# A change to a kernel

A Trainium2 kernel in raw Bass. Each change is traced through the code before it is run; then its result is given, and at the end why.

## The inputs

From the reference program:

~~~python
D_MODEL = 1024
BATCH = 1
SEQ = 1024
DEPTH = 1
DEC_BATCH = 8
DEC_SEQ = 8
PAST_LEN = 8192
PAGE_SIZE = 128
W_LRU = D_MODEL
LRU_BLOCKS = 8
LRU_BW = W_LRU // LRU_BLOCKS
CONV_W = 4
RG_C = 8.0
GLA_HEADS = 4
GLA_DK = (D_MODEL // 2) // GLA_HEADS
GLA_DV = D_MODEL // GLA_HEADS
GATE_RANK = 16
GATE_NORM = 16.0
CHUNK = 64
IN_SIZES = [W_LRU, W_LRU, GLA_HEADS * GLA_DK, GLA_HEADS * GLA_DK,
            GLA_HEADS * GLA_DV, GLA_HEADS * GLA_DV, GATE_RANK, 2 * D_MODEL]
N_IN = sum(IN_SIZES)
IN_SPLITS = [int(s) for s in np.cumsum(IN_SIZES)[:-1]]
EPS = 1e-6
kernel_name = "hawk_gla_parallel_gated_step"
_drawn_inputs = setup_inputs
def setup_inputs(seed: int = 0) -> dict:
    key = jax.random.key(seed)
    ks = jax.random.split(key, 24)
    nrm = lambda k_, shape, s: jax.random.normal(k_, shape, jnp.float32) * s
    u = jax.random.uniform(ks[9], (DEPTH, W_LRU), jnp.float32, 0.9, 0.999)
    s = u ** (1.0 / RG_C)
    lam = jnp.log(s) - jnp.log1p(-s)
    return {
        "x_prompt": nrm(ks[0], (BATCH, SEQ, D_MODEL), 1.0),
        "x_sample": nrm(ks[1], (DEC_BATCH, DEC_SEQ, D_MODEL), 1.0),
        "state_lru_h": nrm(ks[2], (DEPTH, DEC_BATCH, W_LRU), 0.5),
        "state_lru_conv": nrm(ks[3], (DEPTH, DEC_BATCH, CONV_W - 1, W_LRU), 1.0),
        "state_gla": nrm(ks[4], (DEPTH, DEC_BATCH, GLA_HEADS, GLA_DK, GLA_DV), 0.5),
        "norm_g": 1.0 + nrm(ks[5], (DEPTH, D_MODEL), 0.01),
        "w_in": nrm(ks[6], (DEPTH, D_MODEL, N_IN), D_MODEL ** -0.5),
        "conv_w": nrm(ks[7], (DEPTH, CONV_W, W_LRU), CONV_W ** -0.5),
        "conv_b": nrm(ks[8], (DEPTH, W_LRU), 0.01),
        "w_r": nrm(ks[10], (DEPTH, LRU_BLOCKS, LRU_BW, LRU_BW), LRU_BW ** -0.5),
        "b_r": nrm(ks[11], (DEPTH, W_LRU), 0.01),
        "w_i": nrm(ks[12], (DEPTH, LRU_BLOCKS, LRU_BW, LRU_BW), LRU_BW ** -0.5),
        "b_i": nrm(ks[13], (DEPTH, W_LRU), 0.01),
        "lam": lam,
        "w_a2": nrm(ks[14], (DEPTH, GATE_RANK, GLA_HEADS * GLA_DK), GATE_RANK ** -0.5),
        "b_a": nrm(ks[15], (DEPTH, GLA_HEADS * GLA_DK), 0.01),
        "gla_norm_g": 1.0 + nrm(ks[16], (DEPTH, GLA_HEADS * GLA_DV), 0.01),
        "w_lru_o": nrm(ks[17], (DEPTH, W_LRU, D_MODEL), W_LRU ** -0.5),
        "w_gla_o": nrm(ks[18], (DEPTH, GLA_HEADS * GLA_DV, D_MODEL), (GLA_HEADS * GLA_DV) ** -0.5),
        "b_merge": nrm(ks[19], (DEPTH, 2 * D_MODEL), 0.01),
        "w_out": nrm(ks[20], (DEPTH, D_MODEL, D_MODEL), D_MODEL ** -0.5),
        "final_norm_g": 1.0 + nrm(ks[21], (D_MODEL,), 0.01),
    }
def setup_inputs(seed=0):
    import zlib
    import numpy as np
    out = dict(_drawn_inputs(seed))
    spreads = {}
    factors = {'norm_g': 3.746,
     'b_r': 38.698,
     'b_i': 26.418,
     'b_a': 24.294,
     'gla_norm_g': 46.607,
     'b_merge': 28.717,
     'final_norm_g': 30.141,
     'conv_b': 3.263}
    for name, (base, spread) in spreads.items():
        noise = np.random.default_rng([zlib.crc32(name.encode()), seed]).standard_normal(out[name].shape)
        drawn = base * np.exp(spread * noise) if base else spread * noise
        out[name] = __import__('jax').numpy.asarray(drawn.astype(out[name].dtype))
    for name, factor in factors.items():
        out[name] = (out[name] * factor).astype(out[name].dtype)
    return out
~~~

## The kernel

This version passes the check below. Parts that the changes do not touch are left out, as marked.

~~~python
import concourse.bass as bass
from concourse import mybir
from contextlib import ExitStack
F32 = mybir.dt.float32
F32R = mybir.dt.float32r
BF16 = mybir.dt.bfloat16
U32 = mybir.dt.uint32
U16 = mybir.dt.uint16
ALU = mybir.AluOpType
ACT = mybir.ActivationFunctionType
P = 128
D = 1024
KT = D // P
SEQ = 1024
NSEQ, SLEN = 8, 8
STOK = NSEQ * SLEN
SGRP = 32
NTOK = SEQ + STOK
PIECE = 364
PIECES = 3
TOK = PIECE * PIECES
CONV = 4
HIST = CONV - 1
HEADS = 4
# ... lines 25 to 32 left out
PAIRS = NCHUNK // 2
# ... lines 34 to 45 left out
V_BR, V_BI, V_BMA, V_BMB, V_C, V_NC = range(6)
N_LRU, N_GA = 0, 2 * KT
# ... lines 48 to 54 stand in the diff
KH = KT // 2
FORMS = ("A11", "S2", "S1", "S3", "A12", "A22", "S4")
NF = len(FORMS)
SUMS = ("S1", "S2", "S3", "S4")
# ... lines 59 to 64 stand in the diff
REGION = (1, 2, 3, 0)
T_LO = (T2, T1, T3, T4)
HI_AT = (0, 0, 0, 1)
T_SUMS = 8
OFORMS = ("S2", "S1", "S3", "A11", "A22", "S4", "A12")
OPAIRS = NCHUNK // 2
# ... lines 71 to 78 left out
ONE = 1
STARTS_AT_ONE = ("wa2_lo", "wo_lo", "bank_ok0", "bank_ok1", "r_tanh", "i_tanh", "zg_silu", "x_tail", "i_done", "z_silu", "hz_ok",
                 "st0_out", "st_out", "og0_ok", "og1_ok", "merged0", "merged1", "gb_tanh0", "gb_tanh1", "c_full", "c_act", "c_dve", "hz_out")
WIN = 32
# ... lines 83 to 99 left out
def build(nc, t, out):
    ctx = ExitStack()
    with ctx:
        base = -(-nc.sbuf_base // 32) * 32
        def at(name, shape, dt, offset):
            return nc.alloc_sbuf_tensor_at(name, shape, dt, offset=base + offset)
        TILE = TOK * 4
        SLOT = -(-TILE // 32) * 32
        o_xn = 0
# ... lines 109 to 113 left out
        xn = at("xn", [P, 2, KT, TOK], F32R, o_xn)
        raw = at("raw", [P, 2, KT, P], F32, o_raw)
        whi = at("whi", [P, 2, KT, P], F32R, o_hi)
        wlo = at("wlo", [P, 2, KT, P], F32R, o_lo)
        keep = at("keep", [P, KT, TOK], F32, o_keep)
# ... lines 119 to 130 left out
        o_glaconst = a[0]
# ... lines 132 to 172 left out
        act_s = at("act_s", [P, KT, 2, TOK], F32R, o_work)[:, :, :, :].rearrange("p k r n -> p r k n")
# ... lines 174 to 181 left out
        cblk = [at("cblk0", [P, 4, HT], F32, o_keep + HALF), at("cblk1", [P, 4, HT], F32, o_keep)]
        raw2 = at("raw2", [P, 2, KT, P], F32, o_keep + 3 * HALF)
        raws = (raw, raw2)
# ... lines 185 to 190 stand in the diff
        w[0] = o_work
        qb = work("qb", [P, TOK], F32, TILE)
        kb = work("kb", [P, TOK], F32, TILE)
# ... lines 194 to 215 left out
        act_h = at("act_h", [P, KT, 2, TOK], F32R, o_xn)[:, :, :, :].rearrange("p k r n -> p r k n")
        hzs = at("hzs", [P, KT, 2, TOK], F32, o_xn)
# ... lines 218 to 222 left out
        o_yt0 = o_wos + 8 * KH * HD * 4
        woraw = at("woraw", [P, D], F32, o_yt0)
        assert o_yt0 + D * 4 <= nc.sbuf_usable_end - base
# ... lines 226 to 231 stand in the diff
        fng = at("fng", [P, D], F32, o_glaconst)
        ys = at("ys", [STOK, D], F32, o_glaconst + D * 4)
        w[0] = o_xn + 6 * KH * HD * 4
# ... lines 235 to 238 left out
        ps = ctx.enter_context(nc.psum_tensor("ps", [P, 8, 512], F32))
        bankA, bankB = 0, 3
# ... lines 241 to 246 left out
        def slot3(b):
            return ps[:, b:b + PIECES, 0:PIECE]
        def p3(ap):
            return ap.rearrange("p (a b) -> p a b", a=PIECES)
        gates = {"a": nc.dram_tensor("gate_a", (KT, P, TOK), F32, kind="Internal").ap(),
                 "b": nc.dram_tensor("gate_b", (KT, P, TOK), F32, kind="Internal").ap()}
        hz_dram = nc.dram_tensor("branch_a_in", (KT, P, TOK), F32, kind="Internal").ap()
# ... lines 254 to 259 stand in the diff
            return tf[:, REGION[form], HI_AT[form] ^ low]
# ... lines 261 to 277 stand in the diff
            return ctx.enter_context(nc.semaphore(name))
        s = {n: sem(n) for n in (
# ... lines 280 to 286 left out
            "t_sum", "t_hi", "t_lo", "w_sum", "f_hi", "fa_lo", "fs_lo", "prod", "c_sum", "c_gate", "c_out0", "c_out1",
            "passed",
            "alo_in", "alo_hi", "alo_lo", "alo_mm", "alo_first", "alo_ok", "wa2_in", "wa2_hi", "wa2_lo", "att_zero", "c_full", "c_act", "c_dve",
# ... lines 290 to 301 stand in the diff
        bank_ok = [s["bank_ok0"], s["bank_ok1"]]
        gb_tanh = [s["gb_tanh0"], s["gb_tanh1"]]
        mal_in = [s["mal_in0"], s["mal_in1"]]
# ... lines 305 to 324 left out
        w_lo_v = t["w_lru_o"][0].rearrange("(k p) n -> p k n", p=P)
        w_go_v = t["w_gla_o"][0].rearrange("(k p) n -> p k n", p=P)
# ... lines 327 to 330 left out
            return ap.rearrange("p (i w n h m) -> p i w n h m", i=PAIRS, w=2, h=2, m=m)[:, :, w, :, 1, :]
# ... lines 332 to 338 stand in the diff
        def x_ready(tile):
# ... lines 340 to 360 left out
        def x_load(sp, tile):
            src, r0, nr = x_rows[tile]
# ... lines 363 to 375 left out
        def _(sp):
# ... lines 377 to 400 left out
            def load(n, slot, src):
                sp.wait_ge(s["lo_ok"], n - 1)
                sp.sem_inc(s["passed"], 1)
                sp.dma_start(raw[:, slot], src).then_inc(s_raw[slot], 16)
# ... lines 405 to 477 left out
            with sp.Fori(1, HEADS) as h:
# ... lines 479 to 512 stand in the diff
                    sp.wait_ge(merged[j], i + ONE + 1)
                    sp.dma_start(mal[:, j, 0:NTOK], gates["a"][2 * i + (j + 2)][:, 0:NTOK]).then_inc(mal_in[j], 16)
# ... lines 515 to 543 left out
        def _(pool):
# ... lines 545 to 554 left out
            def lo(i, c):
                pool.wait_ge(s["hi_ok"], 2 * i + (c + 1))
                pool.tensor_tensor(wlo[:, c % 2], raw[:, c % 2], whi[:, c % 2].bitcast(F32), ALU.subtract).then_inc(s["lo_ok"], 1)
# ... lines 558 to 589 left out
            def form_lo(f):
                pool.wait_ge(s["f_hi"], f + 1)
                pool.tensor_tensor(wlo[form_slot(f)], weights_of(f), whi[form_slot(f)].bitcast(F32), ALU.subtract).then_inc(s["fa_lo"], 1)
# ... lines 593 to 599 stand in the diff
                q, o = pair_of(f)
                if q is not None and OFORMS[o] in O_ALO:
                    pool.wait_ge(s["o_hi"], f + 1)
                    pool.tensor_tensor(wlo[out_slot(f)], merged_block(q, OFORMS[o]), whi[out_slot(f)].bitcast(F32),
                                       ALU.subtract).then_inc(s["oa_lo"], 1)
        @block.tensor
        def _(pe):
            def split_product(dst, wh, wl, mh, ml, first, last):
# ... lines 608 to 618 stand in the diff
                for j in range(PIECES):
                    ins = piece(c, b, mov, j)
                ins.then_inc(s["job_done"], 1)
# ... lines 622 to 712 left out
            def product(f):
                p, o = divmod(f, NF)
                banks, form, base, first = PRODUCT[o]
                name = FORMS[o]
                if name in PLAIN:
# ... lines 718 to 733 stand in the diff
                    if p > 0:
                        pe.wait_ge(s["c_sum"], 5 * (p - 1) + C_SUM["C12"])
                elif o == 3:
                    pe.wait_ge(s["c_sum"], 5 * p + C_SUM["U2"])
                elif o == 4:
                    pe.wait_ge(s["c_gate"], 5 * p + C_GATE["P1"])
                elif o == 5:
# ... lines 741 to 756 stand in the diff
                        ins = pe.matmul(dst, wl, mh, start=False, stop=(k == KH - 1), skip_group_check=True)
                ins.then_inc(s["prod"], 1)
            for f in range(NF * NP):
                product(f)
            pe.wait_ge(s["c_sum"], 5 * (NP - 1) + C_SUM["C21"])
# ... lines 762 to 767 left out
            for h in range(HEADS):
# ... lines 769 to 775 left out
                def diagonal(n):
                    def emit(b):
                        for c in range(4):
                            for g in range(QUADS):
                                cols = slice((4 * n + c) * P + g * WIN, (4 * n + c) * P + (g + 1) * WIN)
# ... lines 781 to 966 left out
            pe.wait_ge(gb_tanh[0], 1 + ONE)
            for k in range(KT):
                pe.wait_ge(s["act_lo"], k + 1)
                for j in range(PIECES):
                    ins = piece(N_YB, bankA, act_s, j, (k,))
# ... lines 972 to 989 stand in the diff
            piece(N_END - 1, bankB, act_h, 2).then_inc(s["job_done"], 1)
            def out_product(q, o):
# ... lines 992 to 997 left out
                dst = ps[:, out_bank(q, "YZYXYZX"[o]), :]
# ... lines 999 to 1009 stand in the diff
                    pe.wait_ge(s["y_step"], 8 * q + Y_STEP["e12"])
                elif o == 3 and q == 0:
# ... lines 1012 to 1022 left out
                form = (T2, T1, T3, None, T4, None, None)[o]
                block_n = (None, None, None, B11, None, B22, B21)[o]
                start, stop = o in (0, 1, 3), True
                for k in range(KH):
                    wh, wl = whi[out_slot(f)][:, k, :], wlo[out_slot(f)][:, k, :]
                    if form is not None:
                        mh, ml = wf[:, form, 0, k, :], wf[:, form, 1, k, :]
                    else:
                        mh, ml = wb[:, block_n, 0, k, :], wb[:, block_n, 1, k, :]
# ... lines 1032 to 1035 left out
            def sample_block(f, b, mov, start):
                dst = ps[:, b, :]
                for k in range(KH):
                    pe.matmul(dst, whi[out_slot(f)][:, k, :], mov[:, 0, k, :], start=start and k == 0, stop=False, skip_group_check=True)
# ... lines 1040 to 1046 stand in the diff
                pe.wait_ge(s["ys_mm"], 2)
                sample_block(SAMPLE_AT + 1, bankB + 1, wb[:, B22], False)
# ... lines 1049 to 1056 left out
        def _(act):
            def hi(i, c):
                act.wait_ge(s_raw[c % 2], 16 * i + 16 * (c // 2 + 1))
                if not isinstance(i, int) or c >= 2:
                    act.wait_ge(s["job_done"], 2 * i + (c - 1))
                act.activation(whi[:, c % 2], raw[:, c % 2], ACT.Copy).then_inc(s["hi_ok"], 1)
# ... lines 1063 to 1161 left out
            def gate_a(i, b):
                act.wait_ge(s["job_done"], N_GA + i + 1)
                act.activation(p3(gtile[i][:, :]), slot3(b), ACT.Tanh, scale=0.5, bias=dvec[:, i, V_BMA:V_BMA + 1]).then_inc(s["ga_done"], 1)
            def t_hi(form):
                act.activation(t_form(form, 0), t_src(form), ACT.Copy).then_inc(s["t_hi"], 1)
            def form_hi(f):
                p, o = divmod(f, NF)
# ... lines 1169 to 1178 stand in the diff
            def alo_first(j):
                act.wait_ge(s["alo_mm"], j + 1)
# ... lines 1181 to 1209 left out
                act.activation(tile, tile, ACT.Tanh, scale=0.5, bias=dvec[:, i + block // 2, col:col + 1]).then_inc(s["c_gate"], 1)
# ... lines 1211 to 1376 left out
            act_head(HEADS - 1, True)
            act.wait_ge(s["og0_ok"], HEADS + ONE)
            act.wait_ge(s["og1_ok"], HEADS + ONE)
# ... lines 1380 to 1411 stand in the diff
                               wf32[:, :, 1, bass.ds(i, 1), :].rearrange("p f o n -> p f (o n)"), ACT.Copy).then_inc(s["wo_hi"], 1)
            with act.Fori(0, KT // 2 - 1) as i:
                w_out_hi(i)
                for j in range(2):
                    act.wait_ge(s["job_done"], 2 * i + (N_YA + j + 1))
                    hi(i, N_YA + j + 2)
            w_out_hi(KT // 2 - 1)
            def out_hi(f):
# ... lines 1420 to 1424 left out
                if q is None:
                    src = keep[:, o * KH:(o + 1) * KH, SEQ:NTOK]
# ... lines 1427 to 1494 left out
        def _(dve):
# ... lines 1496 to 1613 left out
                dve.tensor_tensor(dst, xn[:, 0, ks, cols].bitcast(F32), xn[:, 1, ks, cols].bitcast(F32), ALU.add).then_inc(s["t_sum"], 1)
            def t_sum(form, left, right, after):
                dve.wait_ge(s["t_sum"], after)
                dve.tensor_tensor(t_src(form), left, right, ALU.subtract).then_inc(s["t_sum"], 1)
# ... lines 1618 to 1647 left out
                dve.tensor_tensor(act_s[:, 1, i, :], keep[:, i, :], act_s[:, 0, i, :].bitcast(F32), ALU.subtract).then_inc(s["act_lo"], 1)
# ... lines 1649 to 1662 left out
            def alo_rest(j):
                cols = slice(j * PIECE, (j + 1) * PIECE)
                dve.wait_ge(s["alo_first"], j + 1)
                dve.tensor_tensor(alo[A2:2 * A2, cols], ps[0:A2, bankA + j, 0:PIECE], alo[0:A2, cols].bitcast(F32),
                                  ALU.subtract).then_inc(s["alo_ok"], 1)
            def t_lo(form, n):
                dve.wait_ge(s["t_hi"], n)
                dve.tensor_tensor(t_form(form, 1), t_src(form), t_form(form, 0).bitcast(F32), ALU.subtract).then_inc(s["t_lo"], 1)
# ... lines 1671 to 1677 stand in the diff
                        dve.wait_ge(s["fs_lo"], 4 * p)
                    ins = dve.tensor_tensor(sum_bank("S1"), block_of(p, "A21"), block_of(p, "A22"), ALU.add)
                elif name == "S2":
                    dve.wait_ge(s["w_sum"], n)
                    ins = dve.tensor_tensor(sum_bank("S2"), sum_bank("S1"), block_of(p, "A11"), ALU.subtract)
                elif name == "S3":
                    dve.wait_ge(s["fs_lo"], 4 * p + 2)
                    ins = dve.tensor_tensor(sum_bank("S3"), block_of(p, "A11"), block_of(p, "A21"), ALU.subtract)
                else:
                    dve.wait_ge(s["fs_lo"], 4 * p + 3)
                    ins = dve.tensor_tensor(sum_bank("S4"), block_of(p, "A12"), sum_bank("S2"), ALU.subtract)
                ins.then_inc(s["w_sum"], 1)
            def form_lo(f):
                dve.wait_ge(s["f_hi"], f + 1)
                dve.tensor_tensor(wlo[form_slot(f)], weights_of(f), whi[form_slot(f)].bitcast(F32), ALU.subtract).then_inc(s["fs_lo"], 1)
# ... lines 1693 to 1716 left out
                        dve.tensor_tensor(block(p - 1, 1), acc["Z"][0], halves2(u2[:, :]), ALU.add).then_inc(s["c_sum"], 1)
# ... lines 1718 to 1728 left out
                    dve.tensor_tensor(halves2(u2[:, :]), acc["Y"][0], halves2(t1[:, :]), ALU.add).then_inc(s["c_sum"], 1)
# ... lines 1730 to 1734 left out
                    dve.tensor_tensor(halves2(u3[:, :]), acc["Y"][0], halves2(t1[:, :]), ALU.add).then_inc(s["c_sum"], 1)
                    dve.wait_ge(s["c_sum"], 5 * p + C_SUM["U3"])
                    dve.tensor_tensor(block(p, 3), acc["Z"][0], halves2(u3[:, :]), ALU.add).then_inc(s["c_sum"], 1)
# ... lines 1738 to 1744 left out
                    dve.tensor_tensor(block(p, 2), acc["Y"][0], halves2(t1[:, :]), ALU.add).then_inc(s["c_sum"], 1)
# ... lines 1746 to 1928 left out
            dve_head(HEADS - 1, True)
            dve.wait_ge(s["st_out"], 16 * HEADS + ONE)
# ... lines 1931 to 1962 stand in the diff
                dve.wait_ge(s["wo_in"], 48 * i + 48)
                dve.tensor_tensor(row(T1, 1), woraw[:, HD:D], woraw[:, 0:HD], ALU.subtract).then_inc(s["wo_sum"], 1)
                dve.tensor_tensor(row(T3, 1), row(T4, 1), woraw[:, HD:D], ALU.subtract).then_inc(s["wo_sum"], 1)
# ... lines 1966 to 1968 left out
                dve.tensor_tensor(row(T4, 1), row(T4, 0), row(T2, 1), ALU.subtract).then_inc(s["wo_sum"], 1)
            def w_out_lo(i):
                low = wf[:, :, 1, bass.ds(i, 1), :].rearrange("p f o n -> p f (o n)")
# ... lines 1972 to 1982 stand in the diff
            def merge_last(j, done):
                cols = columns(j)
                tile, part = keep[:, KT - 1, cols], mal[:, 1, cols]
# ... lines 1986 to 1992 stand in the diff
                    if q > 0:
                        dve.wait_ge(s["o_lo"], 4 * (q - 1) + O_LO["S3"])
                    ins = dve.tensor_tensor(sum_bank("S1"), merged_block(q, "A21"), merged_block(q, "A22"), ALU.add)
# ... lines 1996 to 1999 left out
                    ins = dve.tensor_tensor(sum_bank("S2"), sum_bank("S1"), merged_block(q, "A11"), ALU.subtract)
                elif name == "S4":
                    dve.wait_ge(s["o_lo"], 4 * q + O_LO["S2"])
                    ins = dve.tensor_tensor(sum_bank("S4"), merged_block(q, "A12"), sum_bank("S2"), ALU.subtract)
                else:
                    dve.wait_ge(s["o_lo"], 4 * q + O_LO["S1"])
                    ins = dve.tensor_tensor(sum_bank("S3"), merged_block(q, "A11"), merged_block(q, "A21"), ALU.subtract)
                ins.then_inc(s["o_sum"], 1)
            def out_lo(f):
                q, o = pair_of(f)
                dve.wait_ge(s["o_hi"], f + 1)
                if q is None:
                    src = keep[:, o * KH:(o + 1) * KH, SEQ:NTOK]
# ... lines 2013 to 2145 left out
~~~

## The check

Each version is built for the chip and then run in the instruction-level simulator with its race detector on. The run must end, and the outputs must be finite and agree with the reference within bounds. A version can fail by a data race, a semaphore race, a deadlock, NaN or inf, wrong values, a read of memory that it has not written, or a refusal by the build. The simulator fills memory that was never written with NaN and refuses most reads of bytes that still belong to an earlier tile.

## Change 1, to the kernel above

~~~diff
--- before.py
+++ after.py
@@ -48,7 +48,7 @@
 N_GLA = N_GA + 2
 N_GB = N_GLA + 6 * HEADS
 N_YB = N_GB + 2
-N_YA = N_YB + KT
+N_YA = N_YB + 2
 N_END = N_YA + KT
 HT = NTOK // 2
 HP = HT // 2
@@ -59,6 +59,11 @@
 PLAIN = ("A11", "A12", "A22")
 GATE_PAIRS = [("a", 2), ("a", 4), ("a", 6), ("b", 2), ("b", 4), ("b", 6)]
 NP = len(GATE_PAIRS)
+YB_PAIRS = (2, 4, 6)
+NPT = NP + len(YB_PAIRS)
+F_YB, F_END = NF * NP, NF * NPT
+HZ_GROUPS = ((6, 7), (2,), (3, 4, 5), (0, 1))
+HZ_ORDER = sum(HZ_GROUPS, ())
 C_SUM = {name: n + 1 for n, name in enumerate(("U2", "U3", "C22", "C21", "C12"))}
 C_GATE = {name: n + 1 for n, name in enumerate(("P1", "C22", "C11", "C21", "C12"))}
 T1, T3, T2, T4 = range(4)
@@ -185,6 +190,8 @@
         tf = at("tf", [P, 4, 2, KH, HT], F32R, o_work)
         trow = at("trow", [NTAIL, D], F32, o_work + HALF)
         gtile = [dec, wt]
+        tb = at("tb", [P, 4, 2, KH, HT], F32R, o_xn)
+        tb32 = at("tb32", [P, 4, 2, KH, HT], F32, o_xn)
         assert NTAIL <= P and D * 4 <= HALF
         assert 4 * HALF <= KT * TILE and 3 * HT * 4 <= HALF and 4 * HT * 4 <= HALF and 2 * KT * P * 4 <= HALF
         assert o_work + 8 * HALF <= nc.sbuf_usable_end - base
@@ -226,6 +233,10 @@
         wb = at("wb", [P, 3, 2, KH, HD], F32R, o_xn)
         b11raw = at("b11raw", [P, KH, HD], F32, o_raw)
         mal = at("mal", [P, 2, TOK], F32, o_glaconst)
+        b1 = at("b1", [P, HT], F32, o_glaconst)
+        b2 = at("b2", [P, HT], F32, o_glaconst + HT * 4)
+        b3 = at("b3", [P, HT], F32, o_glaconst + SLOT)
+        assert 2 * HT * 4 <= NTOK * 4 and SLOT + HT * 4 <= TILE + NTOK * 4
         assert o_glaconst + 2 * TILE <= o_work
         ylo = at("ylo", [STOK, D], F32, o_raw)
         yp = at("yp", [STOK, 2, HD], F32, o_raw + D * 4)
@@ -254,6 +265,18 @@
         acc = {"X": (ps[:, 4:6, 0:HP], (4, 5)), "Y": (ps[:, 0:2, 0:HP], (0, 1)), "Z": (ps[:, 2:4, 0:HP], (2, 3))}
         PRODUCT = (("X", None, 0, True), ("Y", T2, None, True), ("Z", T1, None, True), ("Y", T3, None, False),
                    ("X", None, 1, False), ("Y", T4, None, False), ("Z", None, 2, False))
+        accb = {"X": (ps[:, 0:2, 0:HP], (0, 1)), "Y": (ps[:, 4:6, 0:HP], (4, 5)), "Z": (ps[:, 2:4, 0:HP], (2, 3))}
+        bankC = 5
+        def raws_of(p):
+            return raws[p % 2] if p < NP else raw
+        def pair_in(p):
+            return (s_pair[p % 2], 32 * (p // 2 + 1)) if p < NP else (s_pair[0], 32 * (NP // 2 + p - NP + 1))
+        def b_sum(form):
+            return tb32[:, REGION[form], 1]
+        def b_form(form, low):
+            return tb[:, REGION[form], low]
+        def kept(row, half_n):
+            return keep[:, row * KH:(row + 1) * KH, half_n * HT:(half_n + 1) * HT]
         def t_src(form):
             return x22[:, :, :] if form == T4 else tsum[:, form]
         def t_form(form, low):
@@ -261,17 +284,17 @@
         def halves2(ap):
             return ap.rearrange("p (a b) -> p a b", a=2)
         def form_slot(f):
-            n = (f + 2) % 4
+            n = 2 if f == F_END - 1 else (f + 2) % 4
             return slice(None), n // 2, slice(KH * (n % 2), KH * (n % 2) + KH)
         def weights_of(f):
             p, o = divmod(f, NF)
             m, k = {"A11": (0, 0), "A12": (0, 1), "A21": (1, 0), "A22": (1, 1)}.get(FORMS[o], (None, None))
             if m is not None:
-                return raws[p % 2][:, m, k * KH:(k + 1) * KH, :]
+                return raws_of(p)[:, m, k * KH:(k + 1) * KH, :]
             return sum_bank(FORMS[o])
         def block_of(p, name):
             m, k = int(name[1]) - 1, int(name[2]) - 1
-            return raws[p % 2][:, m, k * KH:(k + 1) * KH, :]
+            return raws_of(p)[:, m, k * KH:(k + 1) * KH, :]
         def sum_bank(name):
             return ps[:, 6 if name in ("S1", "S3") else 7, :].rearrange("p (k c) -> p k c", k=KH)
         def sem(name):
@@ -290,12 +313,12 @@
             "g_step", "b_ok", "q_ok", "k_ok", "lev_d", "lev_e", "lev_qk", "vT_ok",
             "kt_d", "kt_e", "kt_ok", "qb_e", "qb_ok", "dlast_ok", "st_ok", "ktm_ok", "att_step", "st0_in", "st_out", "st0_out",
             "smp_hi", "smp_lo", "smask_ok", "sel_ok", "o_sq", "sq_sum", "sq_hi", "sq_lo", "n_rstd", "zg_tanh", "zg_silu", "o_norm", "og0_ok", "og1_ok",
-            "gb_tanh0", "gb_tanh1", "back_in", "hz_in", "bank_ok0", "bank_ok1",
+            "gb_tanh0", "gb_tanh1", "back_in", "bank_ok0", "bank_ok1",
             "wo_in", "wo_sum", "wo_hi", "wo_lo", "mal_in0", "mal_in1", "merged0", "merged1",
             "base_hi", "base_lo", "last_part", "o_sum", "o_hi", "o_lo", "oa_lo", "o_prod", "y_step", "o_p1",
             "ys_p", "ys_mm", "ys_copy", "ys_step", "y_ok", "y_out", "yh_sq", "yh_sum", "yh_rms",
         )}
-        s_x = [sem(f"x_in{n}") for n in range(4)]
+        s_x = [sem(f"tile_in{n}") for n in range(4)]
         s_raw = [sem(f"raw_in{n}") for n in range(2)]
         s_pair = [sem(f"pair_in{n}") for n in range(2)]
         c_out = [s["c_out0"], s["c_out1"]]
@@ -332,7 +355,8 @@
         y_rows = [(out[0][0], n * P, P) for n in range(NCHUNK)] + [(out[1].rearrange("a b d -> (a b) d"), 0, STOK)]
         ORDER = [4, 0, NCHUNK, 5, 1, 6, 2, 7, 3]
         LAST = TTILES - 1
-        X_DONE = [48, 32, 32, 32]
+        HZ_DONE = [48, 32, 32, 32]
+        X_DONE = [HZ_DONE[g] + 16 * len(HZ_GROUPS[g]) for g in range(4)]
         RAW_DONE = 16 * (N_END // 2)
         def slot_of(tile):
             return ys if tile == NCHUNK else yt[tile % 2 + (2 if tile >= OPAIRS else 0)]
@@ -479,34 +503,50 @@
                 load_head(h, range(6))
             for j in range(2):
                 load(N_GB + j, j, w_in[:, :, COL_GB + j * P:COL_GB + (j + 1) * P])
-            for j in range(3):
-                load(N_YB + j, j % 2, w_go_v[:, :, j * P:(j + 1) * P])
+            for j in range(2):
+                load(N_YB + j, j, w_go_v[:, :, j * P:(j + 1) * P])
             sp.wait_ge(s["hz_out"], 16 * KT + ONE)
             sp.wait_ge(s["ga_out"], 32)
             for sm in c_out:
                 sp.wait_ge(sm, 16 * NP)
-            sp.wait_ge(s["job_done"], N_YB)
-            for i in range(KT):
-                sp.dma_start(hzs[:, i, 1, :], hz_dram[i]).then_inc(s["hz_in"], 16)
-            load(N_YB + 3, 1, w_go_v[:, :, 3 * P:4 * P])
+            def load_b_pair(y):
+                for m in range(2):
+                    tile = YB_PAIRS[y] + m
+                    sp.dma_start(raw[:, m], w_go_v[:, :, tile * P:(tile + 1) * P]).then_inc(s_pair[0], 16)
+            def pair_split(p):
+                sp.wait_ge(s["fa_lo"], 3 * p + 3)
+                sp.wait_ge(s["w_sum"], 4 * p + 4)
+            def load_hz(group):
+                for i in HZ_GROUPS[group]:
+                    sp.dma_start(hzs[:, i, 1, :], hz_dram[i]).then_inc(s_x[group], 16)
+            sp.wait_ge(s["lo_ok"], N_YB + 2)
+            load_b_pair(0)
+            sp.wait_ge(s["act_lo"], KT)
+            sp.wait_ge(s["t_sum"], T_SUMS + 4)
             for i in range(2, KT):
-                sp.wait_ge(s["act_lo"], i + 1)
                 sp.dma_start(keep[:, i, 0:NTOK], gates["b"][i][:, 0:NTOK]).then_inc(s["back_in"], 16)
+            for y in range(1, len(YB_PAIRS)):
+                pair_split(NP + y - 1)
+                load_b_pair(y)
+            sp.wait_ge(s["prod"], F_END - NF + 2)
+            load_hz(0)
+            pair_split(NPT - 1)
             for j in range(2):
-                sp.dma_start(mal[:, j, 0:NTOK], gates["a"][j][:, 0:NTOK]).then_inc(mal_in[j], 16)
-            with sp.Fori(2, KT // 2) as i:
-                for j in range(2):
-                    load(2 * i + (N_YB + j), j, w_go_v[:, :, bass.ds(i * 2 * P + j * P, P)])
-            for j in range(2):
-                load(N_YA + j, j, w_lo_v[:, :, j * P:(j + 1) * P])
-            sp.wait_ge(s["job_done"], N_YA)
+                sp.dma_start(raw[:, j], w_lo_v[:, :, j * P:(j + 1) * P]).then_inc(s_raw[j], 16)
+            for group, products in ((1, 3), (2, 4), (3, 6)):
+                sp.wait_ge(s["prod"], F_END - NF + products)
+                load_hz(group)
             def load_wo(i):
                 sp.wait_ge(s["wo_lo"], i + ONE)
                 top, low = t["w_out"][0][bass.ds(i * P, P), :], t["w_out"][0][bass.ds(i * P + KH * P, P), :]
                 sp.dma_start(woraw[:, :], top).then_inc(s["wo_in"], 16)
                 sp.dma_start(wf32[:, T4, 0, bass.ds(i, 1), :].rearrange("p o n -> p (o n)"), low[:, 0:HD]).then_inc(s["wo_in"], 16)
                 sp.dma_start(wf32[:, T4, 1, bass.ds(i, 1), :].rearrange("p o n -> p (o n)"), low[:, HD:D]).then_inc(s["wo_in"], 16)
+            sp.wait_ge(s["prod"], F_END)
             load_wo(0)
+            sp.wait_ge(s["c_gate"], 5 * NPT)
+            for j in range(2):
+                sp.dma_start(mal[:, j, 0:NTOK], gates["a"][j][:, 0:NTOK]).then_inc(mal_in[j], 16)
             with sp.Fori(0, KT // 2 - 1) as i:
                 for j in range(2):
                     load(2 * i + (N_YA + j + 2), j, w_lo_v[:, :, bass.ds(i * 2 * P + (j + 2) * P, P)])
@@ -593,7 +633,13 @@
             for f in range(NF * NP):
                 if FORMS[f % NF] in PLAIN:
                     form_lo(f)
-            with pool.Fori(N_GLA // 2, N_END // 2) as i:
+            with pool.Fori(N_GLA // 2, N_YA // 2) as i:
+                lo(i, 0)
+                lo(i, 1)
+            for f in range(F_YB, F_END):
+                if FORMS[f % NF] in PLAIN:
+                    form_lo(f)
+            with pool.Fori(N_YA // 2, N_END // 2) as i:
                 lo(i, 0)
                 lo(i, 1)
             for f in range(O_PRODS):
@@ -608,11 +654,11 @@
                 pe.matmul(dst, wh, mh, start=first, stop=False)
                 pe.matmul(dst, wh, ml, start=False, stop=False)
                 return pe.matmul(dst, wl, mh, start=False, stop=last)
-            def piece(c, b, mov, j, ks=range(KT)):
+            def piece(c, b, mov, j, ks=range(KT), ends=(0, KT - 1)):
                 for k in ks:
                     cols = columns(j)
                     ins = split_product(part_of(b, j), whi[:, c % 2, k, :], wlo[:, c % 2, k, :],
-                                        mov[:, 0, k, cols], mov[:, 1, k, cols], k == 0, k == KT - 1)
+                                        mov[:, 0, k, cols], mov[:, 1, k, cols], k == ends[0], k == ends[1])
                 return ins
             def job(i, c, b, mov):
                 pe.wait_ge(s["lo_ok"], 2 * i + (c + 1))
@@ -718,16 +764,21 @@
                     pe.wait_ge(s["fa_lo"], 3 * p + PLAIN.index(name) + 1)
                 else:
                     pe.wait_ge(s["fs_lo"], 4 * p + ("S2", "S1", "S3", "S4").index(name) + 1)
-                if p == 0 and form is not None:
-                    pe.wait_ge(s["t_lo"], T_LO.index(form) + 1)
+                in_b = p >= NP
+                if p in (0, NP) and form is not None:
+                    pe.wait_ge(s["t_lo"], (4 if in_b else 0) + T_LO.index(form) + 1)
                 if o == 0:
                     if p == 0:
                         pe.wait_ge(s["ga_done"], 2)
+                    elif p == NP:
+                        pe.wait_ge(bank_ok[0], 1 + ONE)
                     else:
                         pe.wait_ge(s["c_gate"], 5 * (p - 1) + C_GATE["C11"])
                 elif o == 1:
                     if p == 0:
                         pe.wait_ge(s["alo_ok"], PIECES)
+                    elif p == NP:
+                        pe.wait_ge(bank_ok[1], 1 + ONE)
                     else:
                         pe.wait_ge(s["c_sum"], 5 * (p - 1) + C_SUM["C21"])
                 elif o == 2:
@@ -741,16 +792,18 @@
                     pe.wait_ge(s["c_sum"], 5 * p + C_SUM["U3"])
                 else:
                     pe.wait_ge(s["c_sum"], 5 * p + C_SUM["C22"])
-                for j, b in enumerate(acc[banks][1]):
+                src = act_s if in_b else xn
+                for j, b in enumerate((accb if in_b else acc)[banks][1]):
                     for k in range(KH):
                         wh, wl = whi[form_slot(f)][:, k, :], wlo[form_slot(f)][:, k, :]
                         if form is not None:
                             cols = slice(j * HP, (j + 1) * HP)
-                            mh, ml = t_form(form, 0)[:, k, cols], t_form(form, 1)[:, k, cols]
+                            turned = b_form if in_b else t_form
+                            mh, ml = turned(form, 0)[:, k, cols], turned(form, 1)[:, k, cols]
                         else:
                             row, half_n = ((0, 0), (1, 0), (1, 1))[base]
                             cols = slice(half_n * HT + j * HP, half_n * HT + (j + 1) * HP)
-                            mh, ml = xn[:, 0, row * KH + k, cols], xn[:, 1, row * KH + k, cols]
+                            mh, ml = src[:, 0, row * KH + k, cols], src[:, 1, row * KH + k, cols]
                         dst = ps[:, b, 0:HP]
                         pe.matmul(dst, wh, mh, start=first and k == 0, stop=False, skip_group_check=True)
                         pe.matmul(dst, wh, ml, start=False, stop=False, skip_group_check=True)
@@ -972,18 +1025,28 @@
             ins.then_inc(s["job_done"], 1)
             pe.wait_ge(gb_tanh[1], 1 + ONE)
             job(0, N_YB + 1, bankB, act_s)
-            with pe.Fori(1, KT // 2) as i:
+            for f in range(F_YB, F_END):
+                product(f)
+            pe.wait_ge(s["lo_ok"], N_YA + 1)
+            pe.wait_ge(s["c_sum"], 5 * (NPT - 1) + C_SUM["C21"])
+            for n, k in enumerate(HZ_ORDER):
+                pe.wait_ge(s["act_lo"], KT + n + 1)
+                for j in range(PIECES):
+                    ins = piece(N_YA, bankC, act_h, j, (k,), (HZ_ORDER[0], HZ_ORDER[-1]))
+            ins.then_inc(s["job_done"], 1)
+            pe.wait_ge(s["lo_ok"], N_YA + 2)
+            pe.wait_ge(s["c_sum"], 5 * NPT)
+            piece(N_YA + 1, bankB, act_h, 0)
+            piece(N_YA + 1, bankB, act_h, 1)
+            pe.wait_ge(bank_ok[0], 2 + ONE)
+            piece(N_YA + 1, bankB, act_h, 2).then_inc(s["job_done"], 1)
+            with pe.Fori(1, KT // 2 - 1) as i:
                 for j, b in ((0, bankA), (1, bankB)):
-                    pe.wait_ge(bank_ok[j], i + ONE)
-                    job(i, N_YB + j, b, act_s)
-            pe.wait_ge(s["act_lo"], 2 * KT)
-            with pe.Fori(0, KT // 2 - 1) as i:
-                for j, b in ((0, bankA), (1, bankB)):
-                    pe.wait_ge(bank_ok[j], i + (KT // 2 + ONE))
+                    pe.wait_ge(bank_ok[j], i + (1 + ONE))
                     job(i, N_YA + j, b, act_h)
-            pe.wait_ge(bank_ok[0], KT // 2 - 1 + (KT // 2 + ONE))
+            pe.wait_ge(bank_ok[0], KT // 2 - 1 + (1 + ONE))
             job(0, N_END - 2, bankA, act_h)
-            pe.wait_ge(bank_ok[1], KT // 2 - 1 + (KT // 2 + ONE))
+            pe.wait_ge(bank_ok[1], KT // 2 - 1 + (1 + ONE))
             pe.wait_ge(s["lo_ok"], N_END)
             piece(N_END - 1, bankB, act_h, 0).then_inc(s["last_part"], 1)
             piece(N_END - 1, bankB, act_h, 1).then_inc(s["last_part"], 1)
@@ -999,11 +1062,11 @@
                 if o == 0:
                     if q == 0:
                         pe.wait_ge(s["wo_lo"], KH + ONE)
-                        pe.wait_ge(bank_ok[0], KT + ONE)
+                        pe.wait_ge(bank_ok[0], KT // 2 + 1 + ONE)
                     elif q == 2:
                         pe.wait_ge(s["ys_step"], 1)
                         pe.wait_ge(s["ys_copy"], 3)
-                        pe.wait_ge(bank_ok[1], KT + 2 + ONE)
+                        pe.wait_ge(bank_ok[1], KT // 2 + 3 + ONE)
                     else:
                         pe.wait_ge(s["y_step"], 8 * (q // 3) + Y_STEP["y11"])
                 elif o == 2:
@@ -1040,7 +1103,7 @@
                     ins = pe.matmul(dst, wlo[out_slot(f)][:, k, :], mov[:, 1, k, :], start=False, stop=(k == KH - 1), skip_group_check=True)
                 return ins
             def sample_products():
-                pe.wait_ge(bank_ok[1], KT + 1 + ONE)
+                pe.wait_ge(bank_ok[1], KT // 2 + 2 + ONE)
                 pe.wait_ge(s["ys_mm"], 1)
                 sample_block(SAMPLE_AT, bankB, wb[:, B11], True).then_inc(s["ys_p"], 1)
                 sample_block(SAMPLE_AT, bankB + 1, wf[:, T1], True).then_inc(s["o_prod"], 1)
@@ -1169,10 +1232,12 @@
                 name = FORMS[o]
                 if f < 4:
                     act.wait_ge(s["job_done"], N_GA + (2 if f < 2 else 1))
+                elif F_YB <= f < F_YB + 4:
+                    act.wait_ge(s["job_done"], N_YB + (1 if f < F_YB + 2 else 2))
                 else:
-                    act.wait_ge(s["prod"], f - 3)
+                    act.wait_ge(s["prod"], f - (1 if f == F_END - 1 else 3))
                 if name in PLAIN:
-                    act.wait_ge(s_pair[p % 2], 32 * (p // 2 + 1))
+                    act.wait_ge(*pair_in(p))
                 else:
                     act.wait_ge(s["w_sum"], 4 * p + max(SUMS.index(name) + 1, 2))
                 act.activation(whi[form_slot(f)], weights_of(f), ACT.Copy).then_inc(s["f_hi"], 1)
@@ -1380,32 +1445,56 @@
             def gated_hi(i):
                 act.activation(act_s[:, 0, i, :], keep[:, i, :], ACT.Copy).then_inc(s["act_hi"], 1)
             def gate_b(j):
-                act.wait_ge(s["act_lo"], j + 1)
                 act.wait_ge(s["job_done"], N_GB + j + 1)
-                act.activation(p3(keep[:, j, :]), slot3((bankA, bankB)[j]), ACT.Tanh, scale=0.5,
+                act.activation(p3(mal[:, j, :]), slot3((bankA, bankB)[j]), ACT.Tanh, scale=0.5,
                                bias=dvec[:, j, V_BMB:V_BMB + 1]).then_inc(gb_tanh[j], 1)
                 hi(0, N_GB + j + 2)
             for i in range(3):
                 gated_hi(i)
             gate_b(0)
+            act.wait_ge(s["st_out"], 16 * HEADS + ONE)
+            act.wait_ge(s["st0_out"], 16 * HEADS + ONE)
             with act.Fori(3, KT) as i:
                 gated_hi(i)
             gate_b(1)
             def hz_hi(i):
                 act.activation(act_h[:, 0, i, :], hzs[:, i, 1, :], ACT.Copy).then_inc(s["act_hi"], 1)
-            for j in range(2):
-                act.wait_ge(s["job_done"], N_YB + 1 + j)
-                hi(0, N_YB + 2 + j)
-            act.wait_ge(s["hz_in"], 16 * KT)
-            hz_hi(0)
-            hz_hi(1)
-            with act.Fori(1, KT // 2) as i:
-                act.wait_ge(s["job_done"], 2 * i + (N_YB + 1))
-                hi(i, N_YB + 2)
-                hz_hi(2 * i)
-                hz_hi(2 * i + 1)
-                act.wait_ge(s["job_done"], 2 * i + (N_YB + 2))
-                hi(i, N_YB + 3)
+            def hz_group_hi(group):
+                act.wait_ge(s_x[group], X_DONE[group])
+                for i in HZ_GROUPS[group]:
+                    hz_hi(i)
+            def b_hi(form, after):
+                act.wait_ge(s["t_sum"], T_SUMS + after)
+                act.activation(b_form(form, 0), b_sum(form), ACT.Copy).then_inc(s["t_hi"], 1)
+            b_hi(T2, 2)
+            b_hi(T1, 2)
+            form_hi(F_YB)
+            b_hi(T3, 4)
+            b_hi(T4, 4)
+            form_hi(F_YB + 1)
+            form_hi(F_YB + 2)
+            for f in range(F_YB, F_END):
+                p, o = divmod(f, NF)
+                if f + 3 < F_END - 1:
+                    form_hi(f + 3)
+                if o == 1:
+                    act.wait_ge(s["prod"], f)
+                    if p == NP:
+                        act.wait_ge(bank_ok[0], 1 + ONE)
+                    else:
+                        act.wait_ge(s["c_gate"], 5 * p)
+                    act.activation(halves2(b1[:, :]), accb["X"][0], ACT.Copy).then_inc(s["c_gate"], 1)
+                if p == NPT - 1 and o == 4:
+                    act.wait_ge(s["prod"], F_END - NF + 4)
+                    hi(0, N_YA)
+                    hz_group_hi(0)
+                if p == NPT - 1 and o == 5:
+                    form_hi(F_END - 1)
+            hz_group_hi(1)
+            hz_group_hi(2)
+            act.wait_ge(s["prod"], F_END)
+            hi(0, N_YA + 1)
+            hz_group_hi(3)
             def w_out_hi(i):
                 act.wait_ge(s["wo_sum"], 4 * i + 4)
                 act.activation(wf[:, :, 0, bass.ds(i, 1), :].rearrange("p f o n -> p f (o n)"),
@@ -1671,7 +1760,7 @@
             def weight_sum(p, name):
                 n = 4 * p + SUMS.index(name)
                 if name == "S1":
-                    dve.wait_ge(s_pair[p % 2], 32 * (p // 2 + 1))
+                    dve.wait_ge(*pair_in(p))
                     if p == 0:
                         dve.wait_ge(s["tails_ok"], 2)
                     else:
@@ -1931,32 +2020,96 @@
             dve.wait_ge(s["st0_out"], 16 * HEADS + ONE)
             with dve.Fori(0, KT) as i:
                 activation_lo(i)
+            def b_difference(form, left, right, after):
+                dve.wait_ge(s["t_sum"], T_SUMS + after)
+                dve.tensor_tensor(b_sum(form), left, right, ALU.subtract).then_inc(s["t_sum"], 1)
+            def b_lo(form):
+                dve.wait_ge(s["t_hi"], 4 + T_LO.index(form) + 1)
+                dve.tensor_tensor(b_form(form, 1), b_sum(form), b_form(form, 0).bitcast(F32), ALU.subtract).then_inc(s["t_lo"], 1)
+            def branch_b(j):
+                tile = keep[:, j, :]
+                dve.wait_ge(s["job_done"], N_YB + j + 1)
+                dve.wait_ge(gb_tanh[j], 1 + ONE)
+                dve.wait_ge(s["t_sum"], T_SUMS + 4)
+                dve.scalar_tensor_tensor(p3(tile), p3(mal[:, j, :]), 1.0, slot3((bankA, bankB)[j]), ALU.add, ALU.mult).then_inc(bank_ok[j], 1)
+            def hz_lo(n):
+                i = HZ_ORDER[n]
+                dve.wait_ge(s["act_hi"], KT + n + 1)
+                dve.tensor_tensor(act_h[:, 1, i, :], hzs[:, i, 1, :], act_h[:, 0, i, :].bitcast(F32), ALU.subtract).then_inc(s["act_lo"], 1)
+            def gated_block(p, n, product):
+                tile = keep[:, YB_PAIRS[p - NP] + n // 2, n % 2 * HT:(n % 2 + 1) * HT]
+                dve.wait_ge(s["back_in"], 16 * (KT - 2))
+                dve.scalar_tensor_tensor(halves2(tile), halves2(tile), 1.0, product, ALU.add, ALU.mult).then_inc(s["c_gate"], 1)
+            def summed(p, n, name, part, tile):
+                dve.tensor_tensor(halves2(tile), part, halves2(tile), ALU.add).then_inc(s["c_sum"], 1)
+                dve.wait_ge(s["c_sum"], 5 * p + C_SUM[name])
+                gated_block(p, n, halves2(tile))
             dve.wait_ge(s["job_done"], N_YB)
-            dve.memset(mal[:, :, NTOK:TOK], 0.0)
-            def branch_b(i, j):
-                tile = keep[:, 2 * i + j, :]
-                dve.wait_ge(s["job_done"], 2 * i + (N_YB + j + 1))
-                dve.scalar_tensor_tensor(p3(tile), p3(tile), 1.0, slot3((bankA, bankB)[j]), ALU.add, ALU.mult).then_inc(bank_ok[j], 1)
-            def hz_lo(i):
-                dve.wait_ge(s["act_hi"], i + (KT + 1))
-                dve.tensor_tensor(act_h[:, 1, i, :], hzs[:, i, 1, :], act_h[:, 0, i, :].bitcast(F32), ALU.subtract).then_inc(s["act_lo"], 1)
-            for j in range(2):
-                dve.wait_ge(gb_tanh[j], 1 + ONE)
-                branch_b(0, j)
-            for j in range(2):
-                hz_lo(j)
-            dve.wait_ge(s["back_in"], 16 * (KT - 2))
-            with dve.Fori(1, KT // 2) as i:
-                branch_b(i, 0)
-                for j in range(2):
-                    hz_lo(2 * i + j)
-                branch_b(i, 1)
+            b_difference(T1, kept(0, 1), kept(0, 0), 0)
+            b_difference(T2, kept(1, 1), b_sum(T1), 1)
+            b_difference(T4, kept(1, 0), b_sum(T2), 2)
+            b_difference(T3, kept(1, 1), kept(0, 1), 3)
+            branch_b(0)
+            b_lo(T2)
+            weight_sum(NP, "S1")
+            weight_sum(NP, "S2")
+            form_lo(F_YB + 1)
+            branch_b(1)
+            b_lo(T1)
+            form_lo(F_YB + 2)
+            weight_sum(NP, "S3")
+            b_lo(T3)
+            dve.wait_ge(bank_ok[1], 1 + ONE)
+            for f in range(F_YB, F_END):
+                p, o = divmod(f, NF)
+                if o == 0:
+                    if p > NP:
+                        dve.wait_ge(s["prod"], f)
+                        dve.wait_ge(s["c_sum"], 5 * (p - 1) + C_SUM["U2"])
+                        summed(p - 1, 1, "C12", accb["Z"][0], b2[:, :])
+                    form_lo(f + 3)
+                elif o == 2:
+                    dve.wait_ge(s["prod"], f)
+                    dve.wait_ge(s["c_gate"], 5 * p + C_GATE["P1"])
+                    dve.tensor_tensor(halves2(b2[:, :]), accb["Y"][0], halves2(b1[:, :]), ALU.add).then_inc(s["c_sum"], 1)
+                    weight_sum(p, "S4")
+                    if p == NP:
+                        b_lo(T4)
+                elif o == 3 and p < NPT - 1:
+                    form_lo(f + 3)
+                elif o == 4:
+                    dve.wait_ge(s["prod"], f)
+                    dve.tensor_tensor(halves2(b3[:, :]), accb["Y"][0], halves2(b1[:, :]), ALU.add).then_inc(s["c_sum"], 1)
+                    dve.wait_ge(s["c_sum"], 5 * p + C_SUM["U3"])
+                    summed(p, 3, "C22", accb["Z"][0], b3[:, :])
+                    if p < NPT - 1:
+                        weight_sum(p + 1, "S1")
+                        weight_sum(p + 1, "S2")
+                elif o == 5:
+                    dve.wait_ge(s["prod"], f)
+                    gated_block(p, 0, accb["X"][0])
+                    form_lo(f + 3 if p < NPT - 1 else F_END - 1)
+                    if p == NPT - 1:
+                        hz_lo(0)
+                        hz_lo(1)
+                elif o == 6:
+                    dve.wait_ge(s["prod"], f)
+                    summed(p, 2, "C21", accb["Y"][0], b1[:, :])
+                    if p < NPT - 1:
+                        form_lo(f + 3)
+                        weight_sum(p + 1, "S3")
+            hz_lo(2)
+            dve.wait_ge(s["prod"], F_END)
+            summed(NPT - 1, 1, "C12", accb["Z"][0], b2[:, :])
+            for n in range(3, KT):
+                hz_lo(n)
             def merge(i, j):
                 tile, part = keep[:, 2 * i + j, :], mal[:, j, :]
                 dve.wait_ge(s["job_done"], 2 * i + (N_YA + j + 1))
                 dve.wait_ge(mal_in[j], 16 * (i + 1))
-                dve.scalar_tensor_tensor(p3(part), p3(part), 1.0, slot3((bankA, bankB)[j]), ALU.add, ALU.mult).then_inc(bank_ok[j], 1)
-                dve.wait_ge(bank_ok[j], i + (KT // 2 + ONE + 1))
+                first = isinstance(i, int) and 2 * i + j == 0
+                dve.scalar_tensor_tensor(p3(part), p3(part), 1.0, slot3(bankC if first else (bankA, bankB)[j]), ALU.add, ALU.mult).then_inc(bank_ok[j], 1)
+                dve.wait_ge(bank_ok[j], i + (1 + ONE + 1))
                 dve.tensor_tensor(tile, tile, part, ALU.add).then_inc(merged[j], 1)
             def w_out_sums(i):
                 row = lambda form, low: wf32[:, form, low, bass.ds(i, 1), :].rearrange("p o n -> p (o n)")
@@ -1972,11 +2125,14 @@
                 dve.wait_ge(s["wo_hi"], i + 1)
                 dve.tensor_tensor(low, wf32[:, :, 1, bass.ds(i, 1), :].rearrange("p f o n -> p f (o n)"), wf[:, :, 0, bass.ds(i, 1), :].bitcast(F32).rearrange("p f o n -> p f (o n)"),
                                   ALU.subtract).then_inc(s["wo_lo"], 1)
-            with dve.Fori(0, KT // 2 - 1) as i:
+            def w_out_step(i):
                 w_out_sums(i)
                 merge(i, 0)
                 w_out_lo(i)
                 merge(i, 1)
+            w_out_step(0)
+            with dve.Fori(1, KT // 2 - 1) as i:
+                w_out_step(i)
             w_out_sums(KT // 2 - 1)
             w_out_lo(KT // 2 - 1)
             merge(KT // 2 - 1, 0)
@@ -1986,7 +2142,7 @@
                 dve.wait_ge(*done)
                 dve.wait_ge(s["mal_in1"], 16 * (KT // 2))
                 dve.scalar_tensor_tensor(part, part, 1.0, part_of(bankB, j), ALU.add, ALU.mult).then_inc(s["bank_ok1"], 1)
-                dve.wait_ge(s["bank_ok1"], KT + ONE + j)
+                dve.wait_ge(s["bank_ok1"], KT // 2 + 1 + ONE + j)
                 dve.tensor_tensor(tile, tile, part, ALU.add).then_inc(s["merged1"], 1)
             def a_sum(q, name):
                 if name == "S1":
~~~

### Trace

1. Hunks in order.
- Constants: `N_YA = N_YB + 2`; new `YB_PAIRS`, `NPT`, `F_YB`, `F_END`, `HZ_GROUPS`.
- Buffers: `tb`/`tb32` at `o_xn`; `b1`, `b2`, `b3` over `mal`.
- Helpers: `accb`, `bankC = 5`, `raws_of`, `pair_in`, `form_slot` override.
- Semaphores: `hz_in` dropped, `x_in` renamed, `X_DONE` raised.
- SP: branch-b pair loads into `raw`, grouped `hz` loads, later `mal` and `load_wo`.
- Pool: plain low parts split by phase.
- PE: 21 extra products, job `N_YA` on banks 5-7, new `bank_ok` counts.
- ACT: `gate_b` writes `mal`; branch-b form copies; `hz` groups.
- DVE: branch-b differences, sums, gates; pad memset removed; first merge peeled.

2. Constants. N_GA=16, N_GLA=18, N_GB=42, N_YB=44, N_YA=46, N_END=54. NP=6, NPT=9, F_YB=42, F_END=63. Job slots keep their parity. `hi(0, N_YA)` needs `s_raw[0]` at 16*24=384; even jobs 0 through 46 make 24 loads, the last being the direct `dma_start(raw[:, j], ...)`. `RAW_DONE` = 16*27 matches 54 jobs. Closed.

3. Does the removed `dve.memset(mal[:, :, NTOK:TOK], 0.0)` leave NaN for `merge`, which reads all 1092 columns? The activation to `p3(mal[:, j, :])` writes every column of both rows. `b1` and `b2` end at byte 4352 = NTOK*4; `b3` covers 4384 to 6560, before row 1's pad at 8720. The gate loads cover 0:NTOK. The pad stays written.

4. Can ACT overwrite `mal` while `mal` is still needed? `b1` is written after `act.wait_ge(bank_ok[0], 1 + ONE)`, so `branch_b(0)` has read row 0. `b3` follows `dve.wait_ge(bank_ok[1], 1 + ONE)`. The reload of `mal` follows `c_gate` 45, the last gated block. Before all this, `gate_b(0)` writes the former GLA constant area after both `og` waits and job 42; the last readers of those constants are in left-out lines. The dropped `act_lo` wait also used to imply the state waits; `st_out` and `st0_out` are now waited for before `gated_hi(3)`.

5. `tb` over `xn`: the last reader of `xn` is gate-b job 43, and `dve.wait_ge(s["job_done"], N_YB)` covers it. T1 = B12-B11, T2 = B22-T1, T4 = B21-T2, T3 = B22-B12, each with its `t_sum` wait. The low part overwrites the sum in place, but T2 and T4 read their sources earlier on DVE, and `branch_b(0)` waits for `t_sum` 12 before any `b_lo`. High and low order is T2, T1, T3, T4, equal to `T_LO`; PE waits for 5 through 8. `keep` is overwritten only after `t_sum` 12 in `branch_b`, and the SP gate loads also wait for `act_lo` 8.

6. Do the hz tiles land on live forms? Each tile takes 8736 bytes, each form region 17408. T4 is 0-17408, T1 to 34816, T3 to 52224, T2 to 69632. Tiles 6,7 (52416-69888) lie over T2: product count 58, T2 done. Tile 2 (17472-26208) lies over T1: count 59. Tiles 3-5 (26208-52416) touch T1, T3 and T2: count 60. Tiles 0,1 (0-17472) touch T4 and 64 bytes of T1: count 62, so product 61 is done. All close.

7. Weight slots. f=42,43 use slot 0 after job 44, f=44,45 slot 1 after job 45. At the end, f=58,59 take n=0,1; f=60,61 take n=2,3; f=62 is forced to n=2 and waits `prod` 61, so product 60 is done. `hi(0, N_YA)` fills slot 0 after `prod` 60, with 58 and 59 done; `hi(0, N_YA + 1)` waits `prod` 63. Pool follows `f_hi` and `hi_ok`. Its order, A22 of f=61 and then job 46, equals ACT's order (loop f=58, then f=60).

8. `raw` and its semaphore. `s_pair[0]` holds 96 after three gate pairs; the new waits are 128, 160, 192, two DMAs each. The first load follows `lo_ok` 46. Later loads follow `pair_split`: `fa_lo` 3p+3 and `w_sum` 4p+4 cover Pool, DVE and, through `f_hi`, ACT. Does DVE deadlock at o=4 on the next pair? `w_sum` 4p+4 came at o=2, and A22's low part needs only product count 7p+2, already past. No cycle.

9. Counts per pair. `c_gate`: P1 (ACT), C22 at o=4, C11 at o=5, C21 at o=6, C12 at the next o=0. ACT waits 5p before the next P1, DVE waits 5p+1 before the rest, so two incrementers do not confuse a wait. For p=6 the earlier 30 were all by ACT. `c_sum`: U2, U3, C22, C21, C12, agreeing with the table. `fs_lo`: S2, S1, S3, S4; S4's low comes at o=3 before the next `S1` waits 4(p+1). In the last pair it comes at o=5 after `form_hi(62)`.

10. PSUM. X on 0,1 starts after `bank_ok[0]`; Y on 4,5 after `bank_ok[1]`; Z on 2,3 after both. ACT reads X at o=1 while PE writes Y. DVE reads U2 from Y before o=3 accumulates, which waits for U2. C22 and U3 gate o=5 and o=6. Middle pair p=7: C12 of p=6 is read from Z during o=0, and the o=2 product waits for it. The Trainium skill's PSUM page counts a collision by bank and quadrant, so here each reader must be ordered against the other engines' accesses to its bank. Sums in 6 and 7: S3 replaces S1 after `fs_lo` 4p+2, and S4 follows 4p+3.

11. Job 46 uses banks 5-7. Bank 5 was Y, freed by `c_sum` 44; 6 and 7 were freed by `fs_lo` 36, which product 62 awaited. `start` is at k=6 and `stop` at k=1, per bank, matching HZ_ORDER. Job 47 writes 3 and 4 after `c_sum` 45 (Z read), and bank 5 only after `bank_ok[0]` 3, the peeled `merge(0,0)` reading `bankC`. That merge needs job 46, `mal_in0` and `wo_in`, none dependent on job 47. No cycle.

12. `bank_ok` tail. One initial, one branch, four merges: `bank_ok[0]` ends at 6, as `KT // 2 + 1 + ONE` asks. Loop trips i=1,2 wait for 3 and 4; the last pair waits for 5. `bank_ok[1]` is 5 before `merge_last`, whose waits are 6, 7, 8; the sample products wait for 7 and q=2 for 8. Agreement.

13. ACT/DVE ends. `act_hi` goes 8 then HZ_ORDER; DVE uses the same order. ACT at f=60 waits for raw and group 0: SP issues group 0 at count 58 and raw after `w_sum` 36, which DVE gives at f=58. `X_DONE` becomes 80, 48, 80, 64, the base plus 16 per tile; its other uses are left out. `load_wo(0)` waits `prod` 63, the last reader of `act_s`. New operands are SBUF or PSUM on ACT and DVE, with at most one PSUM input.

14. Weighing. The riskiest access is the hz load into the regions of `tb` still feeding products; `sp.wait_ge(s["prod"], F_END - NF + products)` closes it per region. Residual risk is the early `gate_b(0)` write over GLA constants and the unseen `X_DONE` uses. No fault was met in the printed lines, so the forecast is a pass.

Verdict before the run: it passes the check (chance of passing: 79 in 100).

### Result

The version passed the check. It also gave the right result on a Trainium2 chip.

## Why change 1 passed

A near version failed with a data race:

~~~text
RaceCondition: Single-core race (core 0)
WRITE(act_s_90) without proper synchronization with prior op READ(st0_119) that updates st0_out to 65, but this WRITE only waited on st0_out >= 49. The prior op is SDMA packets on HWDGE queue of Activation (qActDynamicHW) engines 0,1,2,3,4,5,6,7,8,9,10,11,12,13,14,15 (#11 on engine 0).
Prior Instruction I-8353 : ACT DMACopy wait:S[c_dve]>=73 out=[dt.float32@out_7_set+98304:[[256, 128], [131072, 8], [1, 256]]] in=[dt.float32@st0_119_set:[[2048, 128], [256, 8], [1, 256]]] queue=qActDynamicHW mode=Copy oob_is_err=True cce_op=AluOpType.bypass single_packet=False ant_dge_precooked=True  update:S[st0_out]+=16
[cut]
~~~

From that version to this one (the hunks that bear on the fault; 13 others are left out):

~~~diff
--- before.py
+++ after.py
@@ -1458,4 +1453,6 @@
                 gated_hi(i)
             gate_b(0)
+            act.wait_ge(s["st_out"], 16 * HEADS + ONE)
+            act.wait_ge(s["st0_out"], 16 * HEADS + ONE)
             with act.Fori(3, KT) as i:
                 gated_hi(i)
~~~

The easiest break was the ACT write of `act_s`, whose bytes overlap `st0`. Before the change, `gate_b(0)` held `act.wait_ge(s["act_lo"], j + 1)`. DVE raises `act_lo` only after its own `st_out` and `st0_out` waits for 16*4+1 = 65, so ACT's later `gated_hi` copies inherited those waits. The change sends the tanh to `mal` and drops that wait.

Two lines now replace it before `act.Fori(3, KT)`: `act.wait_ge(s["st_out"], 16 * HEADS + ONE)` and the same for `st0_out`. The near version lacks them. Its message says the write to `act_s_90` had waited only for `st0_out >= 49`, while the `st0_119` read by I-8353 raises it to 65: the last 16 were unwaited. The writer is likely a `gated_hi` with i of 3 or more; the message, which is cut, does not name the instruction in its printed part. DVE's own writes to `act_s` stand behind the 65.

I-8353 sits on ACT's DMA queue, yet issue there does not order its completion. By the Trainium skill's DMA page only the full semaphore count shows the transfer done. That rule and the message decide the case.

The trace in hindsight. The forecast was right. Step 4 decided it: it saw that the dropped `act_lo` wait "used to imply the state waits" and that both are waited for before `gated_hi(3)`. Step 14 ranked the `hz` loads riskier; the near run stopped at the state wait instead.

Step 10, "C22 and U3 gate o=5 and o=6", has the pairing reversed: the code waits for U3 at o=5 (Y) and for C22 at o=6 (Z). The finding is unaffected.

Steps 4, 13 and 14 left open the readers of the GLA constants and other uses of `X_DONE`, both in left-out lines; step 9's thirty earlier `c_gate` increments also rest partly on them. The result settles these for the simulator, and the chip run gave the right result.

To carry over. When a change drops a wait because its direct operand moved elsewhere, list what that wait also implied through the other engine, such as DMA reads of overlapping bytes, and check that the full semaphore count is still awaited before the next overwrite.
